# A change to a kernel

A Trainium2 kernel in raw Bass. Each change is traced through the code before it is run; then its result is given, and at the end why.

## The inputs

From the reference program:

~~~python
D_MODEL = 1024
BATCH = 1
SEQ = 1024
DEPTH = 1
CHUNK = 64
N_MEM = 256
QBLK = 128
HEAD_DIM = 64
GROUP_W = D_MODEL // 4
D_MIX = 4 * GROUP_W
DIFF_HEADS = GROUP_W // HEAD_DIM
DIFF_QK = HEAD_DIM // 2
CONV_CH = GROUP_W
CONV_K = 31
SWA_HEADS = GROUP_W // HEAD_DIM
SWA_KV_HEADS = max(1, SWA_HEADS // 2)
SWA_WINDOW = 128
SWA_WINDOW_CHUNKS = SWA_WINDOW // CHUNK
FOX_HEADS = GROUP_W // HEAD_DIM
IN_SIZES = (DIFF_HEADS * 2 * DIFF_QK, DIFF_HEADS * 2 * DIFF_QK, DIFF_HEADS * HEAD_DIM,
            2 * CONV_CH,
            SWA_HEADS * HEAD_DIM, SWA_KV_HEADS * HEAD_DIM, SWA_KV_HEADS * HEAD_DIM,
            FOX_HEADS * HEAD_DIM, FOX_HEADS * HEAD_DIM, FOX_HEADS * HEAD_DIM, FOX_HEADS)
N_IN = sum(IN_SIZES)
X_HEADS = 4
X_HEAD_DIM = D_MODEL // X_HEADS
N_EXPERTS = 64
N_GROUPS = 8
TOPK_GROUPS = 4
TOP_K = 6
D_EXPERT = D_MODEL // 4
N_SHARED = 1
D_SHARED = N_SHARED * D_EXPERT
ROUTED_SCALE = 2.5
EXPERT_BLOCK = 128
DEEPNORM_ALPHA = (2 * DEPTH) ** 0.25
~~~

The reference program's inputs, by name, type and shape:

~~~text
x: float32 [1, 1024, 1024]
mem: float32 [1, 256, 1024]
ln_in_g: float32 [1024]
ln_in_b: float32 [1024]
w_in: float32 [1, 1024, 2564]
diff_lq1: float32 [1, 32]
diff_lk1: float32 [1, 32]
diff_lq2: float32 [1, 32]
diff_lk2: float32 [1, 32]
diff_subln_g: float32 [1, 64]
conv_w: float32 [1, 31, 256]
conv_b: float32 [1, 256]
conv_ln_g: float32 [1, 256]
conv_ln_b: float32 [1, 256]
swa_sink: float32 [1, 4]
fox_fb: float32 [1, 4]
w_out: float32 [1, 1024, 1024]
ln1_g: float32 [1, 1024]
ln1_b: float32 [1, 1024]
xq: float32 [1, 1024, 1024]
xkv: float32 [1, 1024, 2048]
xo: float32 [1, 1024, 1024]
ln2_g: float32 [1, 1024]
ln2_b: float32 [1, 1024]
router_w: float32 [1, 1024, 64]
router_bias: float32 [1, 64]
exp_wg: float32 [1, 64, 1024, 256]
exp_wu: float32 [1, 64, 1024, 256]
exp_wd: float32 [1, 64, 256, 1024]
sh_wg: float32 [1, 1024, 256]
sh_wu: float32 [1, 1024, 256]
sh_wd: float32 [1, 256, 1024]
ln3_g: float32 [1, 1024]
ln3_b: float32 [1, 1024]
~~~

## The kernel

This version passes the check below. Parts that the changes do not touch are left out, as marked.

~~~python
from contextlib import ExitStack
import concourse.bass as bass
from concourse import mybir
F32 = mybir.dt.float32
F32R = mybir.dt.float32r
BF16 = mybir.dt.bfloat16
I32 = mybir.dt.int32
ACT = mybir.ActivationFunctionType
ALU = mybir.AluOpType
AX = mybir.AxisListType
P = 128
S = 1024
D = 1024
NT = S // P
KD = D // P
HALF = 512
CHUNK = 64
N_MEM = 256
CONV_K = 31
PAD = CONV_K - 1
X_HEADS = 4
N_EXP = 64
N_GRP = 8
PER_GRP = N_EXP // N_GRP
TOP_GRP = 4
TOP_K = 6
D_EXP = 256
EXP_BLOCK = 128
MAX_BLOCKS = (S * TOP_K) // EXP_BLOCK + N_EXP
LN_EPS = 1e-5
ALPHA = 2.0 ** 0.25
LAMBDA_INIT = 0.2
ROUTED_SCALE = 2.5
NEG = -1e30
SENTINEL = -3e38
TAKEN = 3e38
C_AQ, C_AK, C_AV, C_CU = 0, 256, 512, 768
C_SQ, C_SK, C_SV = 1280, 1536, 1664
C_FQ, C_FK, C_FV, C_FF = 1792, 2048, 2304, 2560
N_IN = 2564
R_LN = {"in": (0, 8), "1": (16, 24), "2": (32, 40)}
R_CONVB, R_CLNG, R_CLNB, R_SUBG, R_CONVW = 48, 50, 52, 54, 55
N_ROWS = R_CONVW + 2 * CONV_K
DIFF_STEPS = 2 * NT * 2
FOX_LOG_AT = DIFF_STEPS + 14
U = 1024
def attention_steps():
    steps = []
    for group, kind, pairs in ((0, "diff", [0]), (1, "diff", [1]), (2, "swa", [0, 1]),
                               (3, "fox", [0]), (4, "fox", [1])):
        for pair in pairs:
            for tile in range(NT):
                for parity in range(2):
                    steps.append((group, kind, pair, parity, tile))
    return steps
def key_tiles(kind, tile):
    return list(range(max(0, tile - 1), tile + 1)) if kind == "swa" else list(range(tile + 1))
# ... lines 58 to 69 left out
    at = {}
# ... lines 71 to 84 left out
def build(nc, ins, out, h_res, h_table, acc):
    STEPS, PLAN = make_plan()
    NS = len(STEPS)
# ... lines 88 to 96 left out
    ATT_ITEMS = n_items
    GROUP_READY = {0: item_of[("v", 0, 1)], 1: item_of[("k", 1)], 2: item_of[("v", 2, 0)],
                   3: item_of[("v", 4, 3)], 4: item_of[("k", 5)]}
    LN_CHUNKS = 2 * KD
# ... lines 101 to 105 left out
    ATT_CHUNKS = n_chunks
    CH_LN = {("in", 0): 1, ("in", 1): 1 + KD, ("1", 0): ATT_CHUNKS}
    CH_MEM = ATT_CHUNKS + KD
    CH_LN["1", 1] = CH_MEM + 4
    CH_X = CH_LN["1", 1] + KD
    CH_LN["2", 0] = CH_X + 16
    CH_LN["2", 1] = CH_LN["2", 0] + KD
    CH_ROUTE = CH_LN["2", 1] + KD
    CH_MOE = CH_ROUTE + 1
    IT_MEM = ATT_ITEMS
    IT_XQ = IT_MEM + 4
    IT_X = IT_XQ + 8
    X_ORDER = [("xs", 0)]
# ... lines 119 to 123 left out
    IT_ROUTE = IT_X + 16
    IT_SH = IT_ROUTE + 1
    with ExitStack() as ctx:
        def sb(name, shape, dt=F32):
            return ctx.enter_context(nc.sbuf_tensor(name, shape, dt))
        def sem(name):
            return ctx.enter_context(nc.semaphore(name))
        W_SLOT = KD * 260
        N_W = 3
        arena_at = -(-nc.sbuf_base // 32) * 32
        arena = sb("arena", [P, 42 * U + 64 + 640 + N_W * W_SLOT])
        at = [0]
        def cut(n):
            a = arena[:, at[0]:at[0] + n]
            at[0] += n
            return a
        def placed(name, first, *shape, dt=F32R):
            return nc.alloc_sbuf_tensor_at(name, [P, *shape], dt, offset=arena_at + 4 * first)
# ... lines 142 to 145 left out
        qkv1 = cut(8 * U)
# ... lines 147 to 149 left out
        misc = cut(640)
        w_ring = cut(N_W * W_SLOT).rearrange("p (n c) -> p n c", n=N_W)
        gb = sb("gb", [P, 2 * U])
        Q = [r[:, 0:4 * U].rearrange("p (m s) -> p m s", m=4) for r in (qkv0, qkv1)]
        K = [r[:, 4 * U:6 * U].rearrange("p (m s) -> p m s", m=2) for r in (qkv0, qkv1)]
        V = [r[:, 6 * U:8 * U].rearrange("p (t c) -> p t c", t=NT) for r in (qkv0, qkv1)]
# ... lines 156 to 166 left out
        ident = sb("ident", [P, P])
# ... lines 168 to 201 left out
        psum = ctx.enter_context(nc.psum_tensor("psum", [P, 8, 512], F32))
        wide = [psum[:, 2 * n:2 * n + 2, :].rearrange("p a b -> p (a b)") for n in range(2)]
        ptb = [psum[:, 4 + n, :] for n in range(2)]
        obank = psum[:, 6, :]
# ... lines 206 to 242 left out
        def slot_view(n, width):
            return w_ring[:, n, 0:KD * width].rearrange("p (k c) -> p k c", k=KD)
        w_loads = []
        use_of = {}
        def add_load(width, parts, users):
            for u in users:
                use_of[u] = len(w_loads)
            w_loads.append((width, parts))
        def cols_of(src, c, n):
            return src[:, :, c:c + n]
# ... lines 253 to 284 left out
        RMS_OF = {}
# ... lines 286 to 290 left out
        SLOT_OF = {0: 0, 1: 1, 2: 0, 3: 1, 4: 0}
        Q_ZEROED = {0: 1, 1: 2, 2: 3, 3: 4, 4: 5}
        Y_CHUNK = {"diff": 0, "swa": 4, "fox": 6}
        VAL = {"diff": V[0], "swa": V[1], "fox": V[0]}
# ... lines 295 to 308 left out
        rank_full, blk_full = sem("rank_full"), sem("blk_full")
        table_ready = sem("table_ready")
# ... lines 311 to 314 left out
        gu_loaded = [sem(f"gu_loaded{n}") for n in range(2)]
        wd_loaded = [sem(f"wd_loaded{n}") for n in range(2)]
        onehot_ready, idx_full, idx_ready = sem("onehot_ready"), sem("idx_full"), sem("idx_ready")
        gathered = [sem(f"gathered{n}") for n in range(2)]
        xt_full, xt_rounded, xt_copied = sem("xt_full"), sem("xt_rounded"), sem("xt_copied")
        gu_rounded, gu_split = sem("gu_rounded"), sem("gu_split")
        gu_full, silu_done, h_ready = sem("gu_full"), sem("silu_done"), sem("h_ready")
        ht_full, ht_copied = sem("ht_full"), sem("ht_copied")
        y_full, y_ready, scattered = sem("y_full"), sem("y_ready"), sem("scattered")
        moe_setup, moe_step = sem("moe_setup"), sem("moe_step")
        pool_pace, out_step = sem("pool_pace"), sem("out_step")
        rw = misc[:, 0:KD * N_EXP].rearrange("p (k e) -> p k e", k=KD)
        rbias = misc[:, KD * N_EXP:KD * N_EXP + N_EXP]
        logitsT = probs_flat[0:N_EXP, 0:U]
        hs = yT_flat[:, 6 * U:8 * U].rearrange("p (k s) -> p k s", k=2)
        hs_tmp = probs_flat[:, U:2 * U]
        r_all = conv_flat
# ... lines 332 to 339 left out
        small = pT_flat[:, U:2 * U]
        top8 = small[:, 0:512].rearrange("p (t g n) -> p t g n", t=NT, g=N_GRP)
        gsum = small[:, 512:608].rearrange("p (t g) -> p t g", t=NT)
        gtop = small[:, 608:672].rearrange("p (t g) -> p t g", t=NT)
        gpen = small[:, 672:736].rearrange("p (t g) -> p t g", t=NT)
        gden = small[:, 736:752].rearrange("p (t g) -> p t g", t=NT)
        nb_i = small[:, 752:816].bitcast(I32)
        nb_f = small[:, 816:1008].rearrange("p (n e) -> p n e", n=3)
        tri_b = sb("tri_b", [P, P], BF16)
        ones_b = sb("ones_b", [P, P], BF16)
        iota_s = sb("iota_s", [P, P])
        pcol = sb("pcol", [P, 4])
        blk_exp = sb("blk_exp", [P, 1])
        table = qkv1[0:1, 7 * U + 768:8 * U].bitcast(I32)
        dest = qkv1[:, 6 * U:6 * U + 512].rearrange("p (e t) -> p e t", e=N_EXP)
        gparts = qkv1[:, 7 * U:7 * U + 768].bitcast(BF16).rearrange("p (e t g) -> p e t g", e=N_EXP, t=NT)
        onehot = conv_flat[:, 0:U].bitcast(BF16).rearrange("p (n t r) -> p n t r", n=2, t=NT)
        h_exp = conv_flat[:, U:U + 512].rearrange("p (n f) -> p n f", n=2)
        hT_exp = conv_flat[:, U + 512:2 * U].rearrange("p (n k r) -> p n k r", n=2, k=2)
        xg = probs_flat[:, 0:2 * U].rearrange("p (n d) -> p n d", n=2)
        y_exp = pT_flat.rearrange("p (n d) -> p n d", n=2)
        slot_cols = sb("slot_cols", [P, 2, NT, 6], BF16)
        d8 = sb("d8", [P, NT])
        blk_base = sb("blk_base", [P, 1])
        idx_new = sb("idx_new", [P, 2], I32)
        gate_new = sb("gate_new", [P, 2])
        idx_now = sb("idx_now", [P, 2], I32)
        gate_now = sb("gate_now", [P, 2])
        idx_tmp = sb("idx_tmp", [P, 2, 2])
        exp_w = [r[:, 0:6 * U] for r in (qkv1, yT_flat)]
        wd_w = [r[:, 4 * U:6 * U].rearrange("p (k c) -> p k c", k=2) for r in exp_w]
        GU_AT = (24 * U, 8 * U)
        gu_w = [placed(f"gu_w{n}", GU_AT[n], KD, 2 * D_EXP, dt=F32) for n in range(2)]
        gu_hi = [placed(f"gu_hi{n}", 4 * U * n, KD, 2 * D_EXP) for n in range(2)]
        gu_lo = [placed(f"gu_lo{n}", GU_AT[n], KD, 2 * D_EXP) for n in range(2)]
        xgT_hi = placed("xgT_hi", 34 * U, 2, KD, P)
        xgT_lo = placed("xgT_lo", 14 * U, 2, KD, P)
        GU_PARTS = 4
        MAX_TURNS = (MAX_BLOCKS + 1) // 2
        block = ctx.enter_context(nc.Block())
        def bcast(name, n):
            return ins[name].rearrange("(o n) -> o n", o=1).broadcast_to([P, n]) \
                if len(ins[name].shape) == 1 else ins[name].broadcast_to([P, n])
        @block.sync
        def _(sp):
# ... lines 385 to 391 left out
            def param_rows(row, src):
                sp.dma_start(rows[row:row + src.shape[0], 0:src.shape[1]], src).then_inc(rows_loaded, 16)
# ... lines 394 to 412 left out
            def load_gb(g, b):
                sp.dma_start(gb[:, 0:U], bcast(g, D)).then_inc(gb_loaded, 16)
                sp.dma_start(gb[:, U:2 * U], bcast(b, D)).then_inc(gb_loaded, 16)
            load_gb("ln_in_g", "ln_in_b")
            def store_residual(ln):
                for t in range(NT):
                    sp.wait_ge(res_ready, NT * ln + t + 1)
                    sp.dma_start(res_dram[t], res_tmp[:, t % 2, :]).then_inc(res_stored[t % 2], 16)
            def load_residual(ln):
                for n in range(2):
                    sp.wait_ge(res_stored[n], 16 * ln * NT // 2)
                for t in range(NT):
                    sp.dma_start(xnorm[str(ln)][:, t, :], res_dram[t]).then_inc(x_loaded[t], 16)
            def load_w(n):
                width, parts = w_loads[n]
                if n >= N_W:
                    sp.wait_ge(wide_full, last_item[n - N_W] + 1)
                if n == len(w_loads) - 1:
                    sp.dma_start(w_ring[:, n % N_W, 0:2 * D].rearrange("p (k c) -> p k c", k=2),
                                 ins["sh_wd"].rearrange("o (k p) c -> p (o k) c", p=P)
                                 ).then_inc(w_loaded[n % N_W], 16)
                    return
                for c, m, src in parts:
                    sp.dma_start(slot_view(n % N_W, width)[:, :, c:c + m], src).then_inc(w_loaded[n % N_W], 16)
# ... lines 437 to 460 left out
            sp.dma_start(rw[:, :, :], ins["router_w"].rearrange("o (k p) e -> p (o k) e", p=P)).then_inc(rw_loaded, 16)
            sp.dma_start(rbias, bcast("router_bias", N_EXP)).then_inc(rw_loaded, 16)
            sp.wait_ge(wide_full, x_item[("xs", 7)] + 1)
            load_residual(2)
# ... lines 465 to 473 left out
            exp_d = ins["exp_wd"].rearrange("o e (k p) c -> (o e) p k c", p=P)
            def load_expert(e, slot):
                for n in range(2):
                    sp.dma_start(gu_w[slot][:, :, D_EXP * n:D_EXP * n + D_EXP],
                                 exp_gu[n][bass.ds(e, 1)].rearrange("o p k f -> p (o k) f")
                                 ).then_inc(gu_loaded[slot], 16)
            def load_expert_down(e, slot):
                sp.dma_start(wd_w[slot], exp_d[bass.ds(e, 1)].rearrange("o p k c -> p (o k) c")
                             ).then_inc(wd_loaded[slot], 16)
            sp.wait_ge(table_ready, 1)
            sp.wait_ge(mix_full, 3 * NT)
            for j in range(2):
                e = sp.value_load(table[0:1, j:j + 1], min_val=0, max_val=N_EXP - 1)
                load_expert(e, j)
                load_expert_down(e, j)
            turns = sp.value_load(table[0:1, P:P + 1], min_val=1, max_val=MAX_TURNS)
            with sp.Fori(0, turns) as i:
                for b in range(2):
                    e = sp.value_load(table[0:1, bass.ds(2 * i + 2 + b, 1)], min_val=0, max_val=N_EXP - 1)
                    sp.wait_ge(gu_full, 2 * i + b + 1)
                    load_expert(e, b)
                    sp.wait_ge(y_full, 2 * i + b + 1)
                    load_expert_down(e, b)
            for b in range(2):
                sp.wait_ge(gu_loaded[b], 32 * turns + 32)
                sp.wait_ge(wd_loaded[b], 16 * turns + 16)
            load_gb("ln3_g", "ln3_b")
            sp.wait_ge(scattered, 32 * turns + 32)
            for t in range(NT):
                sp.dma_start(xnorm["3"][:, t, :], acc_dram[t]).then_inc(x_loaded[t], 16)
            for t in range(NT):
                sp.wait_ge(res_ready, NT * 3 + t + 1)
                sp.dma_start(out_dram[t], xnorm["3"][:, t, :]).then_inc(out_stored, 16)
            sp.wait_ge(out_stored, 16 * NT)
        @block.gpsimd
        def _(pool):
            chain = [0]
            def link(made):
                chain[0] += 1
                made.then_inc(pool_step, 1)
                pool.wait_ge(pool_step, chain[0])
            def select(t, fill, pattern, mult, op, base=0):
                return nc.gpsimd.affine_select(out=t, in_=t, pattern=pattern, compare_op=op,
                                               fill=fill, base=base, channel_multiplier=mult)
            link(nc.gpsimd.memset(ident[:, :], 0.0))
            link(select(ident[:, :], 1.0, [[-1, P]], 1, ALU.not_equal))
            nc.gpsimd.tensor_copy(ident_b[:, :], ident[:, :]).then_inc(consts_ready, 1)
            link(nc.gpsimd.memset(mask_causal[:, :], 0.0))
            select(mask_causal[:, :], NEG, [[-1, P]], 1, ALU.is_ge).then_inc(consts_ready, 1)
# ... lines 523 to 526 left out
            nc.gpsimd.memset(qkv0[:, 0:4 * U], 0.0).then_inc(q_zeroed, 1)
            nc.gpsimd.memset(qkv1[:, 0:4 * U], 0.0).then_inc(q_zeroed, 1)
            def residual(ln, staged):
                pool.wait_ge(gb_loaded, 32 * (ln + 1))
# ... lines 531 to 533 left out
                for t in range(NT):
# ... lines 535 to 541 left out
                    link(nc.gpsimd.tensor_tensor(dst, src[:, t, :], gb[:, 0:U], ALU.mult))
                    nc.gpsimd.tensor_tensor(dst, dst, gb[:, U:2 * U], ALU.add).then_inc(res_ready, 1)
            residual(0, True)
            link(nc.gpsimd.memset(tri_ones, 1.0))
# ... lines 546 to 586 left out
            def gather(slot, wait):
                pool.indirect_dma_start(xg[:, slot, :], None, h_table[:, :],
                                        bass.IndirectOffsetOnAxis(ap=idx_new[:, slot:slot + 1], axis=0)
                                        ).then_inc(gathered[slot], 16)
            for j in range(2):
                pool.wait_ge(idx_ready, j + 1)
                gather(j, None)
            turns = pool.value_load(table[0:1, P:P + 1], min_val=1, max_val=MAX_TURNS)
            with pool.Fori(0, turns) as i:
                for b in range(2):
                    pool.wait_ge(idx_ready, 2 * i + b + 3)
                    pool.sem_inc(pool_pace, 1)
                    pool.wait_ge(xt_full, 4 * i + 2 * b + 2)
                    pool.sem_inc(pool_pace, 1)
# ... lines 601 to 605 left out
                    pool.indirect_dma_start(acc[:, :], bass.IndirectOffsetOnAxis(ap=idx_now[:, b:b + 1], axis=0),
                                            y_exp[:, b, :], None, compute_op=ALU.add).then_inc(scattered, 16)
            pool.wait_ge(scattered, 32 * turns + 32)
            pool.sem_inc(pool_pace, 1)
            for b in range(2):
                pool.wait_ge(gathered[b], 16 * turns + 16)
                pool.sem_inc(pool_pace, 1)
            pool.wait_ge(gb_loaded, 128)
            for t in range(NT):
                pool.wait_ge(ln_done, NT * 3 + t + 1)
                nc.gpsimd.tensor_tensor(xnorm["3"][:, t, :], xnorm["3"][:, t, :], gb[:, 0:U],
                                        ALU.mult).then_inc(out_step, 1)
                pool.wait_ge(out_step, t + 1)
                nc.gpsimd.tensor_tensor(xnorm["3"][:, t, :], xnorm["3"][:, t, :], gb[:, U:2 * U],
                                        ALU.add).then_inc(res_ready, 1)
        @block.tensor
        def _(pe):
            def transposes(chunk, blocks):
                if chunk >= 2:
                    pe.wait_ge(pt_copied, chunk - 1)
                for dst, src in blocks:
                    mm = nc.tensor.transpose(dst, src, ident[0:src.shape[0], 0:src.shape[0]])
                mm.then_inc(pt_full, 1)
# ... lines 629 to 632 left out
            def ln_transposes(which, half, done):
                pe.wait_ge(ln_done, done)
                for k in range(KD):
                    c = CH_LN[which, half] + k
                    transposes(c, [(ptb[c % 2][:, P * n:P * n + P],
                                    xnorm[which][:, 4 * half + n, P * k:P * k + P]) for n in range(4)])
            for half in range(2):
                ln_transposes("in", half, 4 * half + 4)
            def weights(what):
                load = use_of[what]
                pe.wait_ge(w_loaded[load % N_W], w_count[load])
                return slot_view(load % N_W, w_loads[load][0])
            def transposed_projection(dst, w, c0, m=P):
                for half in range(2):
                    for k in range(KD):
                        mm = nc.tensor.matmul(dst[0:m, HALF * half:HALF * half + HALF], w[:, k, c0:c0 + m],
                                              hT[:, k, HALF * half:HALF * half + HALF],
                                              start=(k == 0), stop=(k == KD - 1))
                return mm
# ... lines 652 to 702 left out
            def turn(s):
                _, kind, _, _, tile = STEPS[s]
                keys = key_tiles(kind, tile)
                pe.wait_ge(probs_ready, s + 1)
                parts = [keys[c:c + 4] for c in range(0, len(keys), 4)]
                for n, part in enumerate(parts):
                    c = chunk_of[s] + n
                    transposes(c, [(ptb[c % 2][:, P * b:P * b + P],
                                    probs[:, s % 2, 0, P * (4 * n + b):P * (4 * n + b) + P])
                                   for b in range(len(part))])
# ... lines 713 to 774 left out
            def output_projection(first, src, tile):
                n = first + tile
                if tile >= 2:
                    pe.wait_ge(mix_read, n - 1)
                for c in range(2):
                    for k in range(KD):
                        mm = nc.tensor.matmul(wide[tile % 2][:, HALF * c:HALF * c + HALF],
                                              src[:, k, P * tile:P * tile + P],
                                              big_w[:, k, HALF * c:HALF * c + HALF],
                                              start=(k == 0), stop=(k == KD - 1))
                mm.then_inc(mix_full, 1)
# ... lines 786 to 820 left out
            def x_scores(u):
                head, half = u // 2, u % 2
                item = x_item[("xs", u)]
                pe.wait_ge(wide_read, max(item - 1, IT_XQ + 8))
                for n in range(4):
                    for k in range(2):
                        mm = nc.tensor.matmul(wide[item % 2][:, 256 * n:256 * n + 256],
                                              qxT[:, 2 * head + k, P * (4 * half + n):P * (4 * half + n) + P],
                                              kmT[:, 2 * head + k, :], start=(k == 0), stop=(k == 1))
                mm.then_inc(wide_full, 1)
# ... lines 831 to 858 left out
            pe.wait_ge(rw_loaded, 32)
            transposed_projection(wide[IT_ROUTE % 2], rw, 0, N_EXP).then_inc(wide_full, 1)
            for n in range(4):
                what = ("sg", "su")[n % 2], n // 2
# ... lines 863 to 884 left out
            pe.wait_ge(routed, 1)
            pe.wait_ge(consts_ready, 7)
            sel = rs_selb.rearrange("p t e -> p (t e)")
            nc.tensor.matmul(obank, tri_b[:, :], sel, start=True, stop=True).then_inc(rank_full, 1)
            nc.tensor.matmul(sbank, ones_b[:, :], sel, start=True, stop=True).then_inc(rank_full, 1)
            pe.wait_ge(blk_full, 1)
            nc.tensor.transpose(obank[0:1, 0:P], blk_exp[:, 0:1], ident[:, :]).then_inc(rank_full, 1)
            def frames_of_block(b, count, read):
                pe.wait_ge(onehot_ready, count)
                if read is not None:
                    pe.wait_ge(idx_ready, read)
                for t in range(NT):
                    mm = nc.tensor.matmul(sbank[:, 8 * b:8 * b + 6], onehot[:, b, t, :], slot_cols[:, b, t, :],
                                          start=(t == 0), stop=(t == NT - 1))
                mm.then_inc(idx_full, 1)
            def rows_transposed(b, landed, free):
                pe.wait_ge(gathered[b], landed)
                for n in range(2):
                    if free is not None:
                        pe.wait_ge(xt_copied, free + n)
                    for a in range(4):
                        k = 4 * n + a
                        mm = nc.tensor.transpose(ptb[n][:, P * a:P * a + P], xg[:, b, P * k:P * k + P],
                                                 ident[:, :])
                    mm.then_inc(xt_full, 1)
            pe.wait_ge(table_ready, 1)
            pe.wait_ge(pt_copied, CH_MOE)
            pe.wait_ge(mix_read, 3 * NT)
            for j in range(2):
                frames_of_block(j, j + 1, j or None)
            rows_transposed(0, 16, None)
            turns = pe.value_load(table[0:1, P:P + 1], min_val=1, max_val=MAX_TURNS)
            with pe.Fori(0, turns) as i:
                for b in range(2):
                    pe.wait_ge(xt_copied, 4 * i + 2 * b + 2)
                    pe.wait_ge(gu_split, 2 * GU_PARTS * i + GU_PARTS * b + GU_PARTS)
                    for k in range(KD):
                        for n, (x, w) in enumerate(((xgT_hi, gu_hi), (xgT_hi, gu_lo), (xgT_lo, gu_hi))):
# ... lines 923 to 933 left out
                    pe.wait_ge(ht_copied, 2 * i + b + 1)
                    pe.wait_ge(wd_loaded[b], 16 * i + 16)
                    pe.wait_ge(y_ready, 2 * i + b + 1)
                    for c in range(2):
# ... lines 938 to 943 left out
        def _(act):
            def chunk_full(c):
                act.wait_ge(pt_full, c + 1)
            chunk_full(0)
            nc.scalar.copy(cols[:, :], ptb[0][:, 0:N_ROWS]).then_inc(pt_copied, 1)
            def ln_root(ln, t):
                act.wait_ge(ln_stat, NT * ln + t + 1)
                nc.scalar.activation(rstd[:, t:t + 1], mv[:, t, 1:2], ACT.Sqrt, bias=LN_EPS).then_inc(ln_std, 1)
            def ln_copy(which, half, k):
                c = CH_LN[which, half] + k
                r = R_LN[which]
                chunk_full(c)
                nc.scalar.activation(hT[:, k, HALF * half:HALF * half + HALF], ptb[c % 2], ACT.Identity,
                                     bias=cols[:, r[1] + k:r[1] + k + 1],
                                     scale=cols[:, r[0] + k:r[0] + k + 1]).then_inc(pt_copied, 1)
# ... lines 959 to 967 left out
            def item_full(item):
                act.wait_ge(wide_full, item + 1)
            def augment(pair, slot):
                for p in range(2):
                    row, at0 = 32 * (2 * pair + p), (64, 0)[p]
                    nc.scalar.copy(Q[slot][at0:at0 + 1, p, :], cumT[row:row + 1, :])
                    last = nc.scalar.mul(K[slot][at0 + 32:at0 + 33, p, :], cumT[row:row + 1, :], -1.0)
                last.then_inc(aug_ready, 1)
# ... lines 976 to 1143 left out
            item_full(IT_ROUTE)
            nc.scalar.copy(logitsT, wide[IT_ROUTE % 2][0:N_EXP, :]).then_inc(wide_read, 1)
            chunk_full(CH_ROUTE)
            nc.scalar.activation(rs_scores, ptb[CH_ROUTE % 2].rearrange("p (t e) -> p t e", t=NT),
# ... lines 1148 to 1156 left out
            def copy_rows(b, n, full):
                act.wait_ge(xt_full, full)
                nc.scalar.copy(xgT_hi[:, b, 4 * n:4 * n + 4, :],
                               ptb[n].rearrange("p (k r) -> p k r", k=4)).then_inc(xt_rounded, 1)
            def round_weights(b):
                for q in range(GU_PARTS):
                    nc.scalar.copy(gu_hi[b][:, 2 * q:2 * q + 2, :],
                                   gu_w[b][:, 2 * q:2 * q + 2, :]).then_inc(gu_rounded, 1)
            act.wait_ge(gu_loaded[0], 32)
            round_weights(0)
            for n in range(2):
                copy_rows(0, n, n + 1)
            act.wait_ge(table_ready, 1)
            turns = act.value_load(table[0:1, P:P + 1], min_val=1, max_val=MAX_TURNS)
            with act.Fori(0, turns) as i:
                for b in range(2):
                    act.wait_ge(gu_loaded[1 - b], 32 * i + 32 + 32 * b)
                    round_weights(1 - b)
                    act.wait_ge(gu_full, 2 * i + b + 1)
                    nc.scalar.activation(h_exp[:, b, :], wide[0][:, HALF * b:HALF * b + D_EXP],
# ... lines 1177 to 1185 left out
        def _(dve):
            chain = [0]
            def link(made):
                chain[0] += 1
                made.then_inc(dve_step, 1)
                dve.wait_ge(dve_step, chain[0])
# ... lines 1192 to 1224 left out
            def conv_tap(n):
                c, k = n // CONV_K, n % CONV_K
                w = cols[:, R_CONVW + n:R_CONVW + n + 1]
                if k == 0:
                    dve.wait_ge(glu_done, c + 1)
                    nc.vector.tensor_scalar(zc[:, c, :], z[:, c, 0:S], w, cols[:, R_CONVB + c:R_CONVB + c + 1],
                                            ALU.mult, ALU.add).then_inc(conv_done, 1)
                else:
                    dve.wait_ge(conv_done, n)
                    nc.vector.scalar_tensor_tensor(zc[:, c, :], z[:, c, k:k + S], w, zc[:, c, :],
                                                   ALU.mult, ALU.add).then_inc(conv_done, 1)
            def maxima(s):
                group, kind, pair, parity, tile = STEPS[s]
# ... lines 1238 to 1249 left out
            def normalise(s):
# ... lines 1251 to 1256 left out
                if kind == "diff":
# ... lines 1258 to 1260 left out
                    nc.vector.scalar_tensor_tensor(p[:, 0, 0:n], p[:, 0, 0:n], r[:, 0:1], p[:, 1, 0:n],
                                                   ALU.mult, ALU.add).then_inc(probs_ready, 1)
                    return
                total = sums[:, s % 2, 0:1]
# ... lines 1265 to 1267 left out
                link(nc.vector.reciprocal(r[:, 0:1], total))
                nc.vector.tensor_scalar(p[:, 0, 0:n], p[:, 0, 0:n], r[:, 0:1], None, ALU.mult).then_inc(probs_ready, 1)
            def output_read(pair_step):
                s = 2 * pair_step
                _, kind, pair, _, tile = STEPS[s]
                dve.wait_ge(pv_done, s + 2)
                nc.vector.tensor_copy(yT[:, Y_CHUNK[kind] + pair, P * tile:P * tile + P],
                                      (obank, sbank)[pair_step % 2][:, 0:P]).then_inc(o_read, 1)
            def fox_log():
                x = logf[:, 0]
                link(nc.vector.tensor_tensor(x, x, foxb[:, :].unsqueeze(1).broadcast_to([P, NT, 4]), ALU.add))
                nc.vector.scalar_tensor_tensor(logf[:, 1], x, -1.0, x, ALU.mult, ALU.min).then_inc(fox_z, 1)
                dve.wait_ge(res_ready, NT)
                link(nc.vector.memset(fstat, 0.0))
            def fox_log_end():
                dve.wait_ge(fox_l, 1)
                nc.vector.scalar_tensor_tensor(fstat[:, :, 0:P:32], logf[:, 0], 0.0, logf[:, 1],
                                               ALU.min, ALU.subtract).then_inc(fstat_ready, 1)
# ... lines 1286 to 1327 left out
            def add_products(ln, first):
                def ready(t):
                    n = first + t
                    dve.wait_ge(x_loaded[t], 16 * (ln + 1))
                    dve.wait_ge(mix_full, n + 1)
                    x = xnorm[str(ln)][:, t, :]
                    nc.vector.tensor_tensor(x, x, wide[t % 2], ALU.add).then_inc(mix_read, 1)
                    dve.wait_ge(mix_read, n + 1)
                return ready
# ... lines 1337 to 1348 left out
            def hidden(m):
                dve.wait_ge(wide_read, IT_SH + 2 * m + 2)
                nc.vector.tensor_tensor(hs[:, m, :], hs[:, m, :], hs_tmp, ALU.mult).then_inc(hs_ready, 1)
# ... lines 1352 to 1361 left out
            def take_top(n_take, values, n_values, n_padded, largest):
                for t in range(NT):
                    last = nc.vector.max(largest[:, t, :], values[:, t, 0:n_values])
                link(last)
                link(nc.vector.memset(largest[:, :, n_take:8], SENTINEL))
                for t in range(NT):
                    last = nc.vector.match_replace(values[:, t, 0:n_padded], largest[:, t, :],
                                                   values[:, t, 0:n_padded], TAKEN)
                link(last)
# ... lines 1371 to 1395 left out
            for t in range(NT):
                dve.wait_ge(mix_full, 2 * NT + t + 1)
                x = xnorm["2"][:, t, :]
                nc.vector.scalar_tensor_tensor(x, x, ALPHA, wide[t % 2], ALU.mult, ALU.add).then_inc(mix_read, 1)
            dve.wait_ge(rank_full, 2)
            counts = sbank.rearrange("p (t e) -> p t e", t=NT)
            link(nc.vector.memset(rs_off[:, 0, :], 0.0))
# ... lines 1403 to 1413 left out
                nc.vector.tensor_copy(nb_f[:, dst, 0:k], nb_f[:, src, 0:k])
                link(nc.vector.tensor_tensor(nb_f[:, dst, k:], nb_f[:, src, k:], nb_f[:, src, 0:N_EXP - k], ALU.add))
                src, k = dst, 2 * k
            ends = nb_f[:, src, :]
            starts = nb_f[:, 0, :]
            tmp = nb_f[:, 3 - src, :]
            link(nc.vector.tensor_scalar(tmp, ends, pcol[:, 0:1], None, ALU.is_le))
            link(nc.vector.tensor_reduce(blk_exp[:, 0:1], tmp, AX.X, ALU.add))
            nc.vector.tensor_scalar(blk_exp[:, 0:1], blk_exp[:, 0:1], float(N_EXP - 1), None,
                                    ALU.min).then_inc(blk_full, 1)
            link(nc.vector.tensor_scalar(table[0:1, P:P + 1], ends[0:1, N_EXP - 1:N_EXP], 1.0, None, ALU.add))
            link(nc.vector.tensor_scalar(table[0:1, P:P + 1], table[0:1, P:P + 1], 1, None, ALU.logical_shift_right))
            link(nc.vector.tensor_tensor(starts, ends, starts, ALU.subtract))
            link(nc.vector.tensor_scalar(starts, starts, float(EXP_BLOCK), 1.0, ALU.mult, ALU.add))
            link(nc.vector.tensor_tensor(rs_rank, rs_rank, starts.unsqueeze(1).broadcast_to([P, NT, N_EXP]), ALU.add))
            link(nc.vector.tensor_tensor(rs_rank, rs_rank, rs_sel, ALU.mult))
            link(nc.vector.tensor_scalar(dest.rearrange("p e t -> p t e"), rs_rank, -1.0, None, ALU.add))
            nc.vector.memset(y_exp[:, 0, :], 0.0).then_inc(moe_setup, 1)
            link(nc.vector.memset(blk_base[:, :], 0.0))
            dve.wait_ge(rank_full, 3)
            nc.vector.tensor_copy(table[0:1, 0:P], obank[0:1, 0:P]).then_inc(table_ready, 1)
            dve.wait_ge(table_ready, 1)
            LINKS = 4
            at_link = [0]
            def step(made, i):
                at_link[0] += 1
                made.then_inc(moe_step, 1)
                dve.wait_ge(moe_step, at_link[0] if i is None else 2 * LINKS * i + at_link[0])
            def one_hot(b, e, i):
                step(nc.vector.tensor_scalar(d8[:, :].unsqueeze(1), dest[:, bass.ds(e, 1), :], blk_base[:, 0:1], None,
                                             ALU.subtract), i)
                nc.vector.tensor_copy(slot_cols[:, b, :, 3:6],
                                      gparts[:, bass.ds(e, 1), :, :].rearrange("p o t g -> p (o t) g"))
                step(nc.vector.tensor_scalar(blk_base[:, :], blk_base[:, :], float(EXP_BLOCK), None, ALU.add), i)
                nc.vector.tensor_tensor(onehot[:, b], iota_s[:, :].unsqueeze(1).broadcast_to([P, NT, P]),
                                        d8[:, :].unsqueeze(2).broadcast_to([P, NT, P]),
                                        ALU.is_equal).then_inc(onehot_ready, 1)
            def frames(b, i):
                got = sbank[:, 8 * b:8 * b + 8]
                nc.vector.tensor_reduce(idx_tmp[:, b, 0:1], got[:, 0:2], AX.X, ALU.add)
                nc.vector.tensor_scalar(idx_tmp[:, b, 1:2], got[:, 2:3], pcol[:, 1:2], pcol[:, 2:3],
                                        ALU.mult, ALU.add)
                step(nc.vector.tensor_reduce(gate_new[:, b:b + 1], got[:, 3:6], AX.X, ALU.add), i)
                nc.vector.tensor_tensor(idx_new[:, b:b + 1], idx_tmp[:, b, 0:1], idx_tmp[:, b, 1:2],
                                        ALU.add).then_inc(idx_ready, 1)
            def split_rows(b, count):
                for n in range(2):
                    dve.wait_ge(xt_rounded, count + n + 1)
                    nc.vector.tensor_tensor(xgT_lo[:, b, 4 * n:4 * n + 4, :],
                                            ptb[n].rearrange("p (k r) -> p k r", k=4),
                                            xgT_hi[:, b, 4 * n:4 * n + 4, :].bitcast(F32),
                                            ALU.subtract).then_inc(xt_copied, 1)
            def split_weights(b, first, parts):
                for q in parts:
                    dve.wait_ge(gu_rounded, first + q + 1)
                    nc.vector.tensor_tensor(gu_lo[b][:, 2 * q:2 * q + 2, :], gu_w[b][:, 2 * q:2 * q + 2, :],
                                            gu_hi[b][:, 2 * q:2 * q + 2, :].bitcast(F32),
                                            ALU.subtract).then_inc(gu_split, 1)
            for j in range(3):
                e = dve.value_load(table[0:1, j:j + 1], min_val=0, max_val=N_EXP - 1)
                if j == 2:
                    dve.wait_ge(idx_full, 1)
                one_hot(j % 2, e, None)
                if j < 2:
                    dve.wait_ge(idx_full, j + 1)
                    frames(j, None)
            split_weights(0, 0, range(GU_PARTS))
            split_rows(0, 0)
            turns = dve.value_load(table[0:1, P:P + 1], min_val=1, max_val=MAX_TURNS)
            with dve.Fori(0, turns) as i:
                for b in range(2):
                    dve.wait_ge(idx_ready, 2 * i + b + 1)
                    dve.wait_ge(scattered, 32 * i + 16 * b + 16)
                    nc.vector.tensor_copy(idx_now[:, b:b + 1], idx_new[:, b:b + 1])
                    step(nc.vector.tensor_copy(gate_now[:, b:b + 1], gate_new[:, b:b + 1]), i)
                    e = dve.value_load(table[0:1, bass.ds(2 * i + 3 + b, 1)], min_val=0, max_val=N_EXP - 1)
                    dve.wait_ge(idx_full, 2 * i + b + 2)
                    one_hot(1 - b, e, i)
                    split_weights(1 - b, 2 * GU_PARTS * i + GU_PARTS * (b + 1), range(0, 3))
                    dve.wait_ge(silu_done, 2 * i + b + 1)
                    nc.vector.scalar_tensor_tensor(h_exp[:, b, :], h_exp[:, b, :], gate_now[:, b:b + 1],
                                                   wide[0][:, HALF * b + D_EXP:HALF * b + 2 * D_EXP],
# ... lines 1496 to 1504 left out
def kernel(**inputs):
# ... lines 1506 to 1510 left out
    for name, value in inputs.items():
        a = _np.ascontiguousarray(value)
        arrays[f"in_{name}"] = a
        ins[name] = nc.dram_tensor(f"in_{name}", a.shape, mybir.dt.from_np(a.dtype), kind="ExternalInput").ap()
    out = nc.dram_tensor("out_h", (1, S, D), F32, kind="ExternalOutput").ap()
    h_res = nc.dram_tensor("h_res", (S, D), F32, kind="Internal").ap()
    h_table = nc.dram_tensor("h_table", (S + P, D), F32, kind="Internal").ap()
    acc = nc.dram_tensor("acc", (S + P, D), F32, kind="Internal").ap()
# ... lines 1519 to 1522 left out
~~~

## The check

Each version is built for the chip and then run in the instruction-level simulator with its race detector on. The run must end, and the outputs must be finite and agree with the reference within bounds. A version can fail by a data race, a semaphore race, a deadlock, NaN or inf, wrong values, a read of memory that it has not written, or a refusal by the build. The simulator fills memory that was never written with NaN and refuses most reads of bytes that still belong to an earlier tile.

## Change 1, to the kernel above

~~~diff
--- before.py
+++ after.py
@@ -322,7 +322,7 @@
         ht_full, ht_copied = sem("ht_full"), sem("ht_copied")
         y_full, y_ready, scattered = sem("y_full"), sem("y_ready"), sem("scattered")
         moe_setup, moe_step = sem("moe_setup"), sem("moe_step")
-        pool_pace, out_step = sem("pool_pace"), sem("out_step")
+        pool_pace, sp_pace, out_step = sem("pool_pace"), sem("sp_pace"), sem("out_step")
         rw = misc[:, 0:KD * N_EXP].rearrange("p (k e) -> p k e", k=KD)
         rbias = misc[:, KD * N_EXP:KD * N_EXP + N_EXP]
         logitsT = probs_flat[0:N_EXP, 0:U]
@@ -344,13 +344,16 @@
         gpen = small[:, 672:736].rearrange("p (t g) -> p t g", t=NT)
         gden = small[:, 736:752].rearrange("p (t g) -> p t g", t=NT)
         nb_i = small[:, 752:816].bitcast(I32)
+        turn_i = small[:, 1008:1009].bitcast(I32)
+        blk_row = small[0:1, 0:2 * P]
         nb_f = small[:, 816:1008].rearrange("p (n e) -> p n e", n=3)
         tri_b = sb("tri_b", [P, P], BF16)
         ones_b = sb("ones_b", [P, P], BF16)
         iota_s = sb("iota_s", [P, P])
         pcol = sb("pcol", [P, 4])
-        blk_exp = sb("blk_exp", [P, 1])
-        table = qkv1[0:1, 7 * U + 768:8 * U].bitcast(I32)
+        blk_exp = sb("blk_exp", [P, 2])
+        STREAM1, TURNS, FRESH = P, 2 * P, 2 * P + 8
+        table = misc[0:1, 0:FRESH + 2 * P].bitcast(I32)
         dest = qkv1[:, 6 * U:6 * U + 512].rearrange("p (e t) -> p e t", e=N_EXP)
         gparts = qkv1[:, 7 * U:7 * U + 768].bitcast(BF16).rearrange("p (e t g) -> p e t g", e=N_EXP, t=NT)
         onehot = conv_flat[:, 0:U].bitcast(BF16).rearrange("p (n t r) -> p n t r", n=2, t=NT)
@@ -360,7 +363,7 @@
         y_exp = pT_flat.rearrange("p (n d) -> p n d", n=2)
         slot_cols = sb("slot_cols", [P, 2, NT, 6], BF16)
         d8 = sb("d8", [P, NT])
-        blk_base = sb("blk_base", [P, 1])
+        blk_base = sb("blk_base", [P, 2])
         idx_new = sb("idx_new", [P, 2], I32)
         gate_new = sb("gate_new", [P, 2])
         idx_now = sb("idx_now", [P, 2], I32)
@@ -371,7 +374,7 @@
         GU_AT = (24 * U, 8 * U)
         gu_w = [placed(f"gu_w{n}", GU_AT[n], KD, 2 * D_EXP, dt=F32) for n in range(2)]
         gu_hi = [placed(f"gu_hi{n}", 4 * U * n, KD, 2 * D_EXP) for n in range(2)]
-        gu_lo = [placed(f"gu_lo{n}", GU_AT[n], KD, 2 * D_EXP) for n in range(2)]
+        gu_lo = [placed(f"gu_lo{n}", 16 * U + 4 * U * n, KD, 2 * D_EXP) for n in range(2)]
         xgT_hi = placed("xgT_hi", 34 * U, 2, KD, P)
         xgT_lo = placed("xgT_lo", 14 * U, 2, KD, P)
         GU_PARTS = 4
@@ -482,23 +485,33 @@
                              ).then_inc(wd_loaded[slot], 16)
             sp.wait_ge(table_ready, 1)
             sp.wait_ge(mix_full, 3 * NT)
-            for j in range(2):
-                e = sp.value_load(table[0:1, j:j + 1], min_val=0, max_val=N_EXP - 1)
-                load_expert(e, j)
-                load_expert_down(e, j)
-            turns = sp.value_load(table[0:1, P:P + 1], min_val=1, max_val=MAX_TURNS)
+            for b in range(2):
+                e = sp.value_load(table[0:1, STREAM1 * b:STREAM1 * b + 1], min_val=0, max_val=N_EXP - 1)
+                load_expert(e, b)
+                load_expert_down(e, b)
+            turns = sp.value_load(table[0:1, TURNS:TURNS + 1], min_val=1, max_val=MAX_TURNS)
             with sp.Fori(0, turns) as i:
                 for b in range(2):
-                    e = sp.value_load(table[0:1, bass.ds(2 * i + 2 + b, 1)], min_val=0, max_val=N_EXP - 1)
+                    e = sp.value_load(table[0:1, bass.ds(i + 1 + STREAM1 * b, 1)], min_val=0, max_val=N_EXP - 1)
+                    fresh = sp.value_load(table[0:1, bass.ds(i + FRESH + STREAM1 * b, 1)], min_val=0, max_val=1)
                     sp.wait_ge(gu_full, 2 * i + b + 1)
-                    load_expert(e, b)
+                    sp.sem_inc(sp_pace, 1)
+                    with sp.If(fresh == 1):
+                        load_expert(e, b)
+                    with sp.If(fresh == 0):
+                        sp.sem_inc(gu_loaded[b], 32)
                     sp.wait_ge(y_full, 2 * i + b + 1)
-                    load_expert_down(e, b)
+                    sp.sem_inc(sp_pace, 1)
+                    with sp.If(fresh == 1):
+                        load_expert_down(e, b)
+                    with sp.If(fresh == 0):
+                        sp.sem_inc(wd_loaded[b], 16)
             for b in range(2):
                 sp.wait_ge(gu_loaded[b], 32 * turns + 32)
                 sp.wait_ge(wd_loaded[b], 16 * turns + 16)
             load_gb("ln3_g", "ln3_b")
             sp.wait_ge(scattered, 32 * turns + 32)
+            sp.wait_ge(gu_split, 2 * GU_PARTS * turns + GU_PARTS)
             for t in range(NT):
                 sp.dma_start(xnorm["3"][:, t, :], acc_dram[t]).then_inc(x_loaded[t], 16)
             for t in range(NT):
@@ -591,7 +604,7 @@
             for j in range(2):
                 pool.wait_ge(idx_ready, j + 1)
                 gather(j, None)
-            turns = pool.value_load(table[0:1, P:P + 1], min_val=1, max_val=MAX_TURNS)
+            turns = pool.value_load(table[0:1, TURNS:TURNS + 1], min_val=1, max_val=MAX_TURNS)
             with pool.Fori(0, turns) as i:
                 for b in range(2):
                     pool.wait_ge(idx_ready, 2 * i + b + 3)
@@ -888,7 +901,8 @@
             nc.tensor.matmul(obank, tri_b[:, :], sel, start=True, stop=True).then_inc(rank_full, 1)
             nc.tensor.matmul(sbank, ones_b[:, :], sel, start=True, stop=True).then_inc(rank_full, 1)
             pe.wait_ge(blk_full, 1)
-            nc.tensor.transpose(obank[0:1, 0:P], blk_exp[:, 0:1], ident[:, :]).then_inc(rank_full, 1)
+            nc.tensor.transpose(obank[0:1, 0:P], blk_exp[:, 0:1], ident[:, :])
+            nc.tensor.transpose(obank[0:1, P:2 * P], blk_exp[:, 1:2], ident[:, :]).then_inc(rank_full, 1)
             def frames_of_block(b, count, read):
                 pe.wait_ge(onehot_ready, count)
                 if read is not None:
@@ -913,7 +927,7 @@
             for j in range(2):
                 frames_of_block(j, j + 1, j or None)
             rows_transposed(0, 16, None)
-            turns = pe.value_load(table[0:1, P:P + 1], min_val=1, max_val=MAX_TURNS)
+            turns = pe.value_load(table[0:1, TURNS:TURNS + 1], min_val=1, max_val=MAX_TURNS)
             with pe.Fori(0, turns) as i:
                 for b in range(2):
                     pe.wait_ge(xt_copied, 4 * i + 2 * b + 2)
@@ -1167,7 +1181,7 @@
             for n in range(2):
                 copy_rows(0, n, n + 1)
             act.wait_ge(table_ready, 1)
-            turns = act.value_load(table[0:1, P:P + 1], min_val=1, max_val=MAX_TURNS)
+            turns = act.value_load(table[0:1, TURNS:TURNS + 1], min_val=1, max_val=MAX_TURNS)
             with act.Fori(0, turns) as i:
                 for b in range(2):
                     act.wait_ge(gu_loaded[1 - b], 32 * i + 32 + 32 * b)
@@ -1417,21 +1431,30 @@
             ends = nb_f[:, src, :]
             starts = nb_f[:, 0, :]
             tmp = nb_f[:, 3 - src, :]
+            link(nc.vector.tensor_scalar(turn_i[:, :], ends[:, N_EXP - 1:N_EXP], 1.0, None, ALU.add))
+            link(nc.vector.tensor_scalar(turn_i[:, :], turn_i[:, :], 1, None, ALU.logical_shift_right))
+            nc.vector.tensor_copy(table[0:1, TURNS:TURNS + 1], turn_i[0:1, :])
+            nc.vector.memset(blk_base[:, 0:1], 0.0)
+            link(nc.vector.tensor_copy(blk_base[:, 1:2], turn_i[:, :]))
+            nc.vector.tensor_tensor(pcol[:, 3:4], pcol[:, 0:1], blk_base[:, 1:2], ALU.add)
             link(nc.vector.tensor_scalar(tmp, ends, pcol[:, 0:1], None, ALU.is_le))
             link(nc.vector.tensor_reduce(blk_exp[:, 0:1], tmp, AX.X, ALU.add))
-            nc.vector.tensor_scalar(blk_exp[:, 0:1], blk_exp[:, 0:1], float(N_EXP - 1), None,
+            link(nc.vector.tensor_scalar(tmp, ends, pcol[:, 3:4], None, ALU.is_le))
+            link(nc.vector.tensor_reduce(blk_exp[:, 1:2], tmp, AX.X, ALU.add))
+            nc.vector.tensor_scalar(blk_exp[:, :], blk_exp[:, :], float(N_EXP - 1), None,
                                     ALU.min).then_inc(blk_full, 1)
-            link(nc.vector.tensor_scalar(table[0:1, P:P + 1], ends[0:1, N_EXP - 1:N_EXP], 1.0, None, ALU.add))
-            link(nc.vector.tensor_scalar(table[0:1, P:P + 1], table[0:1, P:P + 1], 1, None, ALU.logical_shift_right))
+            link(nc.vector.tensor_scalar(blk_base[:, 1:2], blk_base[:, 1:2], float(EXP_BLOCK), None, ALU.mult))
             link(nc.vector.tensor_tensor(starts, ends, starts, ALU.subtract))
             link(nc.vector.tensor_scalar(starts, starts, float(EXP_BLOCK), 1.0, ALU.mult, ALU.add))
             link(nc.vector.tensor_tensor(rs_rank, rs_rank, starts.unsqueeze(1).broadcast_to([P, NT, N_EXP]), ALU.add))
             link(nc.vector.tensor_tensor(rs_rank, rs_rank, rs_sel, ALU.mult))
             link(nc.vector.tensor_scalar(dest.rearrange("p e t -> p t e"), rs_rank, -1.0, None, ALU.add))
             nc.vector.memset(y_exp[:, 0, :], 0.0).then_inc(moe_setup, 1)
-            link(nc.vector.memset(blk_base[:, :], 0.0))
             dve.wait_ge(rank_full, 3)
-            nc.vector.tensor_copy(table[0:1, 0:P], obank[0:1, 0:P]).then_inc(table_ready, 1)
+            link(nc.vector.tensor_copy(blk_row, obank[0:1, 0:2 * P]))
+            nc.vector.tensor_copy(table[0:1, 0:2 * P], blk_row)
+            nc.vector.tensor_tensor(table[0:1, FRESH:FRESH + 2 * P - 1], blk_row[:, 1:2 * P], blk_row[:, 0:2 * P - 1],
+                                    ALU.not_equal).then_inc(table_ready, 1)
             dve.wait_ge(table_ready, 1)
             LINKS = 4
             at_link = [0]
@@ -1440,11 +1463,12 @@
                 made.then_inc(moe_step, 1)
                 dve.wait_ge(moe_step, at_link[0] if i is None else 2 * LINKS * i + at_link[0])
             def one_hot(b, e, i):
-                step(nc.vector.tensor_scalar(d8[:, :].unsqueeze(1), dest[:, bass.ds(e, 1), :], blk_base[:, 0:1], None,
+                step(nc.vector.tensor_scalar(d8[:, :].unsqueeze(1), dest[:, bass.ds(e, 1), :], blk_base[:, b:b + 1], None,
                                              ALU.subtract), i)
                 nc.vector.tensor_copy(slot_cols[:, b, :, 3:6],
                                       gparts[:, bass.ds(e, 1), :, :].rearrange("p o t g -> p (o t) g"))
-                step(nc.vector.tensor_scalar(blk_base[:, :], blk_base[:, :], float(EXP_BLOCK), None, ALU.add), i)
+                step(nc.vector.tensor_scalar(blk_base[:, b:b + 1], blk_base[:, b:b + 1], float(EXP_BLOCK), None,
+                                             ALU.add), i)
                 nc.vector.tensor_tensor(onehot[:, b], iota_s[:, :].unsqueeze(1).broadcast_to([P, NT, P]),
                                         d8[:, :].unsqueeze(2).broadcast_to([P, NT, P]),
                                         ALU.is_equal).then_inc(onehot_ready, 1)
@@ -1470,7 +1494,8 @@
                                             gu_hi[b][:, 2 * q:2 * q + 2, :].bitcast(F32),
                                             ALU.subtract).then_inc(gu_split, 1)
             for j in range(3):
-                e = dve.value_load(table[0:1, j:j + 1], min_val=0, max_val=N_EXP - 1)
+                at = STREAM1 * (j % 2) + j // 2
+                e = dve.value_load(table[0:1, at:at + 1], min_val=0, max_val=N_EXP - 1)
                 if j == 2:
                     dve.wait_ge(idx_full, 1)
                 one_hot(j % 2, e, None)
@@ -1479,14 +1504,14 @@
                     frames(j, None)
             split_weights(0, 0, range(GU_PARTS))
             split_rows(0, 0)
-            turns = dve.value_load(table[0:1, P:P + 1], min_val=1, max_val=MAX_TURNS)
+            turns = dve.value_load(table[0:1, TURNS:TURNS + 1], min_val=1, max_val=MAX_TURNS)
             with dve.Fori(0, turns) as i:
                 for b in range(2):
                     dve.wait_ge(idx_ready, 2 * i + b + 1)
                     dve.wait_ge(scattered, 32 * i + 16 * b + 16)
                     nc.vector.tensor_copy(idx_now[:, b:b + 1], idx_new[:, b:b + 1])
                     step(nc.vector.tensor_copy(gate_now[:, b:b + 1], gate_new[:, b:b + 1]), i)
-                    e = dve.value_load(table[0:1, bass.ds(2 * i + 3 + b, 1)], min_val=0, max_val=N_EXP - 1)
+                    e = dve.value_load(table[0:1, bass.ds(i + 1 + b + STREAM1 * (1 - b), 1)], min_val=0, max_val=N_EXP - 1)
                     dve.wait_ge(idx_full, 2 * i + b + 2)
                     one_hot(1 - b, e, i)
                     split_weights(1 - b, 2 * GU_PARTS * i + GU_PARTS * (b + 1), range(0, 3))
~~~

### Trace

1. Diff, in order.
- New semaphore `sp_pace`.
- `turn_i` is column 1008 of `small` and `blk_row` its columns 0..255. `blk_exp` and `blk_base` grow to two columns.
- `table` moves from qkv1 to `misc[0:1, 0:520]`, with STREAM1=128, TURNS=256, FRESH=264.
- `gu_lo` moves from 24U/8U to 16U/20U.
- SP loads each expert only when `fresh == 1`, otherwise it increments the semaphores itself. It also gains a tail wait on `gu_split`.
- PE transposes two columns of `blk_exp` into `obank`.
- DVE builds turns, two expert rows and fresh flags. `one_hot` uses a base per slot, and the table indices change.

2. Index map. Stream 0 takes blocks 0..turns-1 and stream 1 takes turns..2*turns-1. MAX_BLOCKS = 48+64 = 112, so turns ≤ 56. SP preloads row[0] and row[128]. In trip 0 it loads row[1] and row[129]; in trip 55, row[56] and row[184]. All are below 256.

3. DVE before the loop: `at` = 0, 128, 1, into slots 0, 1, 0. In trip 0, b=0 uses slot 1 with row[0+1+0+128]=row[129]; b=1 uses slot 0 with row[2]. In trip 10 these are row[139] and row[12]. Each slot advances one block per use, matching its `blk_base` column, which steps by 128 from 0 and from turns*128. Rows and experts agree.

4. Does row 1 name the right experts? `pcol[:, 3:4]` = p + turns, and counting `ends <= turns+p` gives the expert of block turns+p. The clamp to 63 covers blocks past the end. There `dest - blk_base` is outside 0..127, so no one-hot entry matches. With an odd total, the last stream 1 block is such an empty block. The prefetched block `turns` of stream 0 is framed but never scattered inside the loop.

5. Fresh flags: FRESH[k] = row[k+1] != row[k], k=0..254. Trip i reads 264+i and 392+i, which compare the next expert with the present one in each stream. The highest read is 392+55=447, inside the written 264..518. Column 519 is never written as a flag and is never read.

6. DVE same-engine hazards. `turn_i` is linked twice. The `memset` of base column 0 and the copy to `table[TURNS]` precede a linked copy to base column 1. `pcol[:, 3:4]` is written unlinked, but two linked instructions follow before its read. `tmp` is overwritten only after the linked first reduce. The second reduce is linked before the clamp. The base is multiplied under a link. `blk_row` is linked before both readers. `table_ready` sits on the last of the table writes, and VectorE's queue is strict FIFO. The Trainium skill ("VectorE: DVE Perf Modes") warns of stale reads between adjacent dependent operations; none is left here.

7. Does `table` in misc hit a live `rw` or `rbias`? `rw` is read by the projection that increments `wide_full`. ACT waits `item_full(IT_ROUTE)`, and the routing results DVE builds on come after that. `rbias` columns 512..519 overlap the flags, but routing is finished when the ranks are used. 520 ≤ 640 columns. Other uses of misc are in left-out lines.

8. `small` is `pT_flat[:, U:2U]`, which is `y_exp[:, 1]`. The setup memset touches only `y_exp[:, 0]`. `blk_row` covers `top8`, which group selection has finished with. Column 1008 is just past `nb_f` (816..1007).

9. PE: two fp32 transposes into `obank` columns 0..127 and 128..255, one bank. Both come after `blk_full`, and `rank_full` is on the second. TensorE completes matmuls in order, so 3 covers both. Nothing accumulates there.

10. Skipping a load requires intact weights. `gu_w` is at 24..28U and 8..12U, `wd_w` at 28..30U and 12..14U. `gu_hi` occupies 0..8U, `gu_lo` now 16..24U, `xgT_lo` 14..16U, `xgT_hi` 34..36U. None overlaps a weight source. The former in-place `gu_lo` would have destroyed it, and the move removes that.

11. Semaphores on the skip path. `sp.sem_inc(gu_loaded[b], 32)` follows `gu_full >= 2i+b+1`. PE reaches that through `gu_split`, `gu_rounded` and ACT's wait on `gu_loaded`, so earlier DMA increments have all arrived. `wd_loaded` gets 16 after `y_full`, which PE produces after waiting on it. Exactly one branch runs since the flag is 0 or 1. Totals stay 32*turns+32 and 16*turns+16.

12. WAR on `gu_hi` and `gu_lo`: in trip i, b=0, ACT waits `gu_loaded[1] >= 32i+32`. For i=0 that is the preload, before any reader. For i=1 it is 64, given after SP saw `gu_full >= 2`, the last reader of slot 1. The `sp_pace` increment carries that wait ahead of the branch. DVE's split follows `gu_rounded`, so the same chain protects `gu_lo`.

13. Tail. Final DVE splits for the never-run turn write `gu_lo` without a PE reader. The count is 4 + 8*turns, and SP now waits for `2*GU_PARTS*turns + GU_PARTS`, the same number. This matters if `xnorm["3"]` is at 16..24U, and the wait closes that. The fourth part of each loop split is in left-out lines; `range(0, 3)` leaves it to them, unchanged.

14. Head of the new region. What lives at 16..24U when `split_weights(0, 0, ...)` first writes `gu_lo[0]`? The passing code had no `gu_split` wait at the tail, although late splits wrote 24..28U and late rounding 0..4U. That points to `xnorm["3"]`, and perhaps `xnorm["2"]`, at 16..24U. DVE's own adds into `xnorm["2"]` precede the split. A store of it to `acc` must also have completed; that store and its wait are left out. DVE reaches the split through `gu_rounded`, `gu_loaded[0]` and SP's stream, so an SP wait would cover it. A wait held only by Pool would not by itself reach DVE ahead of the split. The printed lines do not decide this.

15. Scatter: blocks still go 0, 1, 0, 1 with the same `scattered` counts. Only the order of fp32 additions changes. Pad handling is unchanged.

16. Weighing: index maps, flags, counts and links all close on printed lines. The riskiest new access is the write to `gu_lo` at 16..24U. Its end is closed by the added `gu_split` wait. Its start depends on an unseen store of `xnorm["2"]`, and a race there would be the first failure. The forecast is a pass, with that reservation.

Verdict before the run: it passes the check (chance of passing: 66 in 100).

### Result

The version passed the check.

## Why change 1 passed

A near version failed with a data race:

~~~text
RaceCondition: Single-core race (core 0)
WRITE(arena) without proper synchronization with prior op WRITE(gu_lo0_53) which is DVE instruction #2305, but this WRITE is only synchronized with DVE instructions through #2304. The current op is SDMA packets on HWDGE queue of SP (qSPDynamicHW) engines 0,1,2,3,4,5,6,7,8,9,10,11,12,13,14,15 (#321 on engine 0).
Prior Instruction I-7722 : DVE TensorTensor wait:S[gu_rounded]>=R[DVE_tmp_7634] out=[dt.float32r@gu_lo0_53_set+3072:[[4096, 128], [1, 1024]]] in=[dt.float32@gu_w0_49_set+3072:[[4096, 128], [1, 1024]], dt.float32@gu_hi0_51_set+3072:[[4096, 128], [1, 1024]]] op=AluOpType.subtract  update:S[gu_split]++1
[cut]
~~~

From that version to this one:

~~~diff
--- before.py
+++ after.py
@@ -512,4 +512,5 @@
             load_gb("ln3_g", "ln3_b")
             sp.wait_ge(scattered, 32 * turns + 32)
+            sp.wait_ge(gu_split, 2 * GU_PARTS * turns + GU_PARTS)
             for t in range(NT):
                 sp.dma_start(xnorm["3"][:, t, :], acc_dram[t]).then_inc(x_loaded[t], 16)
~~~

The weak place is the tail. The change moves `gu_lo[0]` from 24U to `16 * U + 4 * U * n`, columns 16U..20U. In the last trip, at b = 1, DVE still splits weights for slot 0, for a turn that never runs. No PE matmul reads that result, and DVE issues its fourth part after the last increments that lead to `y_full` and `scattered`, so neither implies that the split has finished. SP then loads `xnorm["3"]`.

The near version had only `sp.wait_ge(scattered, 32 * turns + 32)` between `load_gb` and that load. Its message names I-7722, a DVE subtract into `gu_lo0_53` at offset 3072. That is 3 * 1024, the fourth of the four parts. The other side is an SP-queue SDMA write to `arena`, ordered only through DVE #2304, while the split is #2305. The SDMA write is the `xnorm["3"]` load: the two versions differ only in the wait before it, and those loads are the only SP writes on chip that follow the wait.

The added `sp.wait_ge(gu_split, 2 * GU_PARTS * turns + GU_PARTS)` asks for 8 * turns + 4: four parts before the loop plus eight per trip. So every split has completed before the load. In the kernel before the change, the address protected this: the late slot 0 split wrote 24U..28U. The deciding rule comes from the message: two writes to the same bytes need an ordering, and a wait on another chain gives none for #2305.

The trace in hindsight. The forecast was right. Step 13 decided it: it found the splits without a PE reader, counted 4 + 8*turns and named the added wait. Steps 13 and 14 only guessed that `xnorm["3"]` lies at 16U..24U; the message shows an SP-queue write overlapping `gu_lo0_53`, which supports that for slot 0. Step 14 left open the first write of `gu_lo[0]` after the unseen store of `xnorm["2"]`; the pass settles it for the simulator only. Step 7 left other uses of `misc` to unprinted lines, and step 13 left the fourth part there; the message shows that part as #2305. Step 12's role for `sp_pace` was not run separately.

To carry over. When a scratch buffer moves to a new address, check its last writes, prefetch work with no consumer included, against whatever next reuses those bytes, and look for a wait on the writer's own semaphore at its full final count.
